# A change to a kernel

A Trainium2 kernel in raw Bass. Each change is traced through the code before it is run; then its result is given, and at the end why.

## The inputs

From the reference program:

~~~python
D_MODEL = 1024
BATCH = 1
SEQ = 512
DEPTH = 1
GRID_W = 64
CTX_LEN = 256
RET_HEADS = 4
RET_DK = D_MODEL // RET_HEADS
RET_DV = 2 * D_MODEL // RET_HEADS
RET_CHUNK = 128
DIFF_DH = 64
DIFF_HEADS = D_MODEL // (2 * DIFF_DH)
DIFF_DV = 2 * DIFF_DH
Q_BLOCK = 128
N_EXPERTS = 32
TOP_K = 4
D_FF = D_MODEL
SWIGLU_LIMIT = 7.0
SWIGLU_ALPHA = 1.702
MOE_BLOCK = 128
ROPE_BASE = 10000.0
EPS = 1e-6
RET_QK_W = RET_HEADS * RET_DK
RET_V_W = RET_HEADS * RET_DV
DIFF_QK_W = DIFF_HEADS * 2 * DIFF_DH
DIFF_V_W = DIFF_HEADS * DIFF_DV
IN_SPLITS = (RET_QK_W, RET_QK_W, RET_V_W, RET_V_W, DIFF_QK_W, DIFF_QK_W, DIFF_V_W, D_MODEL, D_MODEL)
IN_COLS = sum(IN_SPLITS)
kernel_name = "hybrid_retention_diffattn_moe_dit_block"
_drawn_inputs = setup_inputs
def setup_inputs(seed: int = 0) -> dict:
    key = jax.random.key(seed)
    ks = jax.random.split(key, 32)
    f32 = jnp.float32
    nrm = lambda k, shape, s: jax.random.normal(k, shape, f32) * s
    decay_base = jnp.asarray(np.log(2.0 ** (5 + np.arange(RET_HEADS)) - 1.0), f32)
    return {
        "x": nrm(ks[0], (BATCH, SEQ, D_MODEL), 1.0),
        "c": nrm(ks[1], (BATCH, D_MODEL), 1.0),
        "ctx": nrm(ks[2], (BATCH, CTX_LEN, D_MODEL), 1.0),
        "c_ctx": nrm(ks[3], (D_MODEL,), 1.0),
        "norm1_g": 1.0 + nrm(ks[4], (DEPTH, D_MODEL), 0.1),
        "norm2_g": 1.0 + nrm(ks[5], (DEPTH, D_MODEL), 0.1),
        "w_mod": nrm(ks[6], (DEPTH, D_MODEL, 6 * D_MODEL), 0.5 * D_MODEL ** -0.5),
        "b_mod": nrm(ks[7], (DEPTH, 6 * D_MODEL), 0.02),
        "w_in": nrm(ks[8], (DEPTH, D_MODEL, IN_COLS), D_MODEL ** -0.5),
        "ret_decay_logit": decay_base[None, None, :] + nrm(ks[9], (DEPTH, 2, RET_HEADS), 0.1),
        "ret_norm_g": 1.0 + nrm(ks[10], (DEPTH, RET_HEADS, RET_DV), 0.1),
        "diff_q_norm_g": 1.0 + nrm(ks[11], (DEPTH, DIFF_DH), 0.1),
        "diff_k_norm_g": 1.0 + nrm(ks[12], (DEPTH, DIFF_DH), 0.1),
        "diff_lambda": nrm(ks[13], (DEPTH, 4, DIFF_DH), 0.1),
        "diff_norm_g": 1.0 + nrm(ks[14], (DEPTH, DIFF_DV), 0.1),
        "w_br_ret": nrm(ks[15], (DEPTH, RET_V_W, D_MODEL), RET_V_W ** -0.5),
        "w_br_diff": nrm(ks[16], (DEPTH, DIFF_V_W, D_MODEL), DIFF_V_W ** -0.5),
        "w_out": nrm(ks[17], (DEPTH, D_MODEL, D_MODEL), D_MODEL ** -0.5),
        "router_w": nrm(ks[18], (DEPTH, D_MODEL, N_EXPERTS), D_MODEL ** -0.5),
        "router_b": nrm(ks[19], (DEPTH, N_EXPERTS), 0.01),
        "exp_w1": nrm(ks[20], (DEPTH, N_EXPERTS, D_MODEL, 2 * D_FF), D_MODEL ** -0.5),
        "exp_b1": nrm(ks[21], (DEPTH, N_EXPERTS, 2 * D_FF), 0.02),
        "exp_w2": nrm(ks[22], (DEPTH, N_EXPERTS, D_FF, D_MODEL), D_FF ** -0.5),
        "exp_b2": nrm(ks[23], (DEPTH, N_EXPERTS, D_MODEL), 0.02),
    }
def setup_inputs(seed=0):
    import zlib
    import numpy as np
    out = dict(_drawn_inputs(seed))
    spreads = {}
    factors = {'ret_norm_g': 3.147,
     'diff_q_norm_g': 5.822,
     'diff_k_norm_g': 6.012,
     'diff_lambda': 8.0,
     'diff_norm_g': 2.776,
     'router_b': 4.099,
     'exp_b1': 8.0,
     'exp_b2': 8.0}
    for name, (base, spread) in spreads.items():
        noise = np.random.default_rng([zlib.crc32(name.encode()), seed]).standard_normal(out[name].shape)
        drawn = base * np.exp(spread * noise) if base else spread * noise
        out[name] = __import__('jax').numpy.asarray(drawn.astype(out[name].dtype))
    for name, factor in factors.items():
        out[name] = (out[name] * factor).astype(out[name].dtype)
    return out
~~~

## The kernel

This version passes the check below. Parts that the changes do not touch are left out, as marked.

~~~python
import math
from contextlib import ExitStack
import concourse.bass as bass
from concourse import mybir
F32 = mybir.dt.float32
F32R = mybir.dt.float32r
BF16 = mybir.dt.bfloat16
I32 = mybir.dt.int32
U32 = mybir.dt.uint32
ALU = mybir.AluOpType
ACT = mybir.ActivationFunctionType
AX = mybir.AxisListType
P = 128
# ... lines 14 to 16 left out
LT = L // P
# ... lines 18 to 20 left out
TT = T // P
COL = 512
KH = 4
NRAW = 2
# ... lines 25 to 32 stand in the diff
GRID_W = 64
GRID_H = L // GRID_W
DH = 64
HG = 4
GROUPS = 2
N_EXPERTS = 32
TOP_K = 4
# ... lines 40 to 44 left out
H = P // 2
SLOTS_H = L // H
FULL, REST = divmod(L * TOP_K, (SLOTS_H - 1) * H + 1)
OVER = FULL * (SLOTS_H - 2) + max(0, (REST - 1) // H - 1)
MAX_BLOCKS = N_EXPERTS + OVER
# ... lines 50 to 75 left out
MOE0, MOE_N = OUT0 + 4, 12
FIRST = 8
FIRST_DOWN, LAST_DOWN = (0, 1, 2), (3,)
C_ID = 0
C_TRI = C_ID + P
C_WIN = C_TRI + P
WIN = 2 * L - P
C_ROPE_R = C_WIN + WIN
# ... lines 84 to 90 left out
N_CONST = C_EYE3 + N_EXPERTS
# ... lines 92 to 100 left out
A_XN = 4096
A_GFB, A_GAB, A_A2B, A_SH2B = 8192, 9216, 10240, 11264
A_H2T = 0
A_HT = 12288
A_BSRC = 2048
A_GAP = 13312
# ... lines 107 to 113 stand in the diff
QK_BANKS = (1, 2, 3, 4)
def extra_k_bank(h):
    return 1 if h else 0
# ... lines 117 to 139 left out
def chunk(i, j):
    return j if isinstance(i, int) and i == 0 else i * MOE_N - (MOE_N - FIRST) + j
def rounds(i, j):
    first = (j if isinstance(i, int) and i == 0 else j - (MOE_N - FIRST)) % ERAW
    before = (first < MOD_SLOTS) + (first + MOD_SLOTS < MOD_N) + (first in OUT_RAW[::3])
    if isinstance(i, int) and i == 0:
# ... lines 146 to 149 left out
def raw_slot(i, j):
    return j % ERAW if isinstance(i, int) and i == 0 else (j - (MOE_N - FIRST)) % ERAW
# ... lines 152 to 171 left out
def build(nc, a, scratch):
    mod_d, h2_d, list_d, acc_d, accr_d = scratch
    ctx = ExitStack()
    with ctx:
# ... lines 176 to 179 left out
        cst = sb("cst", [P, N_CONST])
        raw_at = (nc.sbuf_base + 31) // 32 * 32
        raw = sb("raw", [P, RSLOTS, KH, COL])
        piece_parts = nc.alloc_sbuf_tensor_at("piece_parts", [P, 2, D], F32R, offset=raw_at + 4 * 2 * KH * COL)
        whi = sb("whi", [P, NSPL, KH, COL], F32R)
        wlo = sb("wlo", [P, NSPL, KH, COL], F32R)
# ... lines 186 to 189 left out
        ar_at = (nc.sbuf_base + 31) // 32 * 32
        ar = sb("ar", [P, A_WORDS])
        v_high = nc.alloc_sbuf_tensor_at("v_high", [P, TT, DV], F32R, offset=ar_at + 4 * A_V)
        v_low = nc.alloc_sbuf_tensor_at("v_low", [P, TT, DV], F32R, offset=ar_at + 4 * A_RAWQK)
# ... lines 194 to 199 stand in the diff
        ones = sb("ones", [P, 16])
        ss = sb("ss", [P, 16])
        sm = sb("sm", [P, 16])
        rs = sb("rs", [P, 16])
        rs2 = sb("rs2", [P, 8])
        half = sb("half", [P, 16])
# ... lines 206 to 211 left out
        nmx = sb("nmx", [P, 2, 2])
# ... lines 213 to 216 left out
        def F(off, *shape):
            n = 1
            for s in shape:
                n *= s
            v = ar[:, off:off + n]
            if len(shape) == 1:
                return v
            names = "abc"[:len(shape)]
            return v.rearrange("p (%s) -> p %s" % (" ".join(names), " ".join(names)),
                               **{names[k]: shape[k] for k in range(len(shape) - 1)})
        ps = ctx.enter_context(nc.psum_tensor("ps", [P, 8, 512], F32))
        psf = ps[:, :, :].rearrange("p b n -> p (b n)")
        ident = cst[:, C_ID:C_ID + P]
# ... lines 230 to 244 left out
        e_hi = sem("e_hi")
        e_lo = sem("e_lo")
        e_used = sem("e_used")
# ... lines 248 to 323 left out
        n2_done = sem("n2_done")
# ... lines 325 to 338 left out
        listed = sem("listed")
# ... lines 340 to 343 left out
        gathered = sem("gathered")
# ... lines 345 to 349 left out
        cur_ready = sem("cur_ready")
# ... lines 351 to 356 left out
        glu_done = sem("glu_done")
# ... lines 358 to 374 left out
        bias_lo = sem("bias_lo")
        stored = sem("stored")
        gate_buf = [F(A_TMP, 2, COL)[:, c % 2, :] for c in range(KC)] + [F(A_OY + c % 7 * COL, COL) for c in range(KC)]
        hh = [h[:, :, :].rearrange("p a b -> p (a b)").rearrange("p (s k n) -> p s k n", s=3, k=KH) for h in (hhi, hlo)]
        bias = [hh[0][:, 2, q, :] for q in range(2)]
        sel, sel2, fold = (hh[0][:, 2, 2, k * P:(k + 1) * P] for k in range(3))
        bias2 = hh[0][:, 2, 3, :]
        low_bank = [hh[1][H:P, 2, k, :] for k in range(KH)]
        low_banks = hh[1][H:P, 2, :, :]
        out_w = [[w[:, 0:KC, L:T], v[:, 0], v[:, 1], w[:, 0:KH, 0:L]] for w, v in ((hhi, whi), (hlo, wlo))]
# ... lines 385 to 387 left out
        mod_hl = [(yhi[:, :, :], ylo[:, :, :]), (whi[:, 1], wlo[:, 1]), mod_h, (yhi[:, :, :], ylo[:, :, :])]
        crow = F(A_XT, P)[0:2 * KC, :]
        piece = raw[:, 2, :, :].rearrange("p k n -> p (k n)").rearrange("p (a n) -> p a n", a=2)
        piece_acc, piece_b = (raw[:, 3, 2 * k:2 * k + 2, :].rearrange("p k n -> p (k n)") for k in range(2))
# ... lines 392 to 399 stand in the diff
        count_i = sb("count_i", [1, 2], I32)
        cur = sb("cur", [P, 2], I32)
        cur_of = [sb(f"cur{k}", [P, 2], I32) for k in range(2)]
        nxt = sb("nxt", [P, 2], I32)
        half_rows = sb("half_rows", [P, 2], I32)
        soon = sb("soon", [P, 2], I32)
        lamt = F(A_GAP, 4, DH)
        linit = F(A_GAP + 4 * DH, N_EXPERTS, 2).bitcast(I32)
        lgt = F(A_GAP + 4 * DH + 2 * N_EXPERTS, 4, 8)
        lgx = F(A_GAP + 4 * DH + 2 * N_EXPERTS + 32, 8)
        rt = [A_RT]
# ... lines 411 to 422 left out
        gate = R(LT, TOP_K)
        gsum = R(LT, 2)
        logit = R(LT, N_EXPERTS)
        onehot = R(LT * TOP_K, N_EXPERTS)
        mask3 = R(LT, N_EXPERTS)
        slot = R(LT * TOP_K)
        junk32 = R(N_EXPERTS)
        lrow = R(LT * TOP_K).bitcast(I32)
        lval = R(LT * TOP_K, 2).bitcast(I32)
# ... lines 432 to 435 left out
        slots_i = F(A_SLOTS + P, P).bitcast(I32)
        earlier = F(A_SLOTS + 2 * P, LT, N_EXPERTS)
        place1 = F(A_SLOTS + 3 * P, LT, 2)
        first = F(A_SLOTS + 3 * P + 2 * LT, 2, 2)
# ... lines 440 to 446 stand in the diff
        b2 = F(A_GAB, COL)
        q_high, k_high = yhi[:, 2:4, :], ylo[:, 2:4, :]
        ret_q, ret_k = F(A_QT, 2, L), F(A_KT, 2, T)
# ... lines 450 to 456 left out
        def _(sp):
            def load(src, base, per, i, j, cols=COL):
                m = base - RET0 + j - NRAW + 1
                if isinstance(i, int) and per * i + base - RET0 + j < NRAW:
# ... lines 461 to 466 left out
                if cols != COL:
                    dst = dst.rearrange("p k (s n) -> p (k s) n", n=cols)
# ... lines 469 to 474 left out
            sp.dma_start(cst[:, C_ID:C_ID + P], a["consts"][:, C_ID:C_ID + P]).then_inc(s_cvec, 16)
# ... lines 476 to 565 left out
            for t in range(LT):
                sp.dma_start(F(A_XN, LT, D)[:, t, :], a["x"][t * P:(t + 1) * P, :]).then_inc(s_x[t // 2], 16)
# ... lines 568 to 571 left out
            for r in range(4):
                sp.dma_start(F(A_BSRC, D)[32 * r:32 * r + 32, :], a["exp_b1"][:, r // 2 * D:(r // 2 + 1) * D]).then_inc(b_loaded, 16)
            def one(e):
                return slice(e, e + 1) if isinstance(e, int) else bass.ds(e, 1)
            def load_w1(e, i, j):
# ... lines 577 to 581 left out
                sp.dma_start(e_raw[raw_slot(i, j)], a["exp_w1"][one(e), j * P:(j + 1) * P, :].rearrange(
                    "o p n -> p (o n)")).then_inc(e_loaded[raw_slot(i, j)], 16)
            def load_w2(e, i, j, k):
                sp.wait_ge(e_lo, chunk(i, j) - ERAW + 1)
                sp.dma_start(e_raw[raw_slot(i, j)].rearrange("p (a n) -> p a n", a=2),
                             a["exp_w2"][one(e), k * 2 * P:(k + 1) * 2 * P, :].rearrange(
                                 "o (a p) n -> p (o a) n", p=P)).then_inc(e_loaded[raw_slot(i, j)], 16)
            for j in range(RSLOTS - 1):
                load_w1(0, 0, j)
            for t in range(LT):
                sp.wait_ge(xn_done, 2 * t + 2)
                sp.dma_start(a["out"][t * P:(t + 1) * P, :], F(A_XN, LT, D)[:, t, :]).then_inc(stored, 16)
# ... lines 594 to 600 left out
                sp.wait_ge(n2_done, t + 1)
# ... lines 602 to 622 left out
            end = sp.value_load(count_i[0:1, 1:2], min_val=N_EXPERTS - 1, max_val=MAX_BLOCKS - 1)
# ... lines 624 to 629 left out
            sp.wait_ge(stored, 16 * LT)
        @block.gpsimd
        def _(pool):
# ... lines 633 to 668 left out
            for k in range(3):
                if k == 2:
                    pool.wait_ge(hi_made, 1)
                    pool.dma_start(cst[:, P:N_CONST], a["consts"][:, P:N_CONST]).then_inc(s_const, 16)
# ... lines 673 to 712 left out
            def list_tile(t, k0=0, k1=TOP_K):
                pool.wait_ge(route_ready, t + 1)
                for n in range(t * TOP_K + k0, t * TOP_K + k1):
                    pool.indirect_dma_start(list_d, bass.IndirectOffsetOnAxis(ap=lrow[:, n:n + 1], axis=0),
                                            lval[:, n, :], None).then_inc(listed, 16)
            def gather(rows, half=False):
                pool.indirect_dma_start(F(A_XG, D)[0:H] if half else F(A_XG, D), None, h2_d,
                                        bass.IndirectOffsetOnAxis(ap=rows, axis=0),
                                        bounds_check=L - 1, oob_is_err=False).then_inc(gathered, 16)
# ... lines 722 to 733 left out
            pool.tensor_copy(cur_of[0][:, :], firsti[:, 0, :]).then_inc(cur_ready, 1)
            pool.wait_ge(xt_turned, 2)
            pool.wait_ge(gathered, 16)
            gather(firsti[:, 1, 0:1])
            pool.wait_ge(listed, 16 * LT * TOP_K)
# ... lines 739 to 753 left out
            def next_gather(i, place2, made, half):
                pool.wait_ge(xt_turned, i * 2 + 4)
                pool.wait_ge(gathered, i * 16 + 32)
# ... lines 757 to 762 left out
            def rows_of(i, place, half, buf):
# ... lines 764 to 767 left out
                if buf is None:
                    if not isinstance(i, int) or i > FIRST_LATE:
                        pool.tensor_copy(cur[0:H, :], soon[0:H, :]).then_inc(cur_ready, 1)
                        pool.wait_ge(cur_ready, i)
# ... lines 772 to 775 left out
                else:
                    pool.tensor_copy(cur_of[buf][0:m, :], entries(place, half)).then_inc(cur_ready, 1)
# ... lines 778 to 796 left out
            pool.wait_ge(stored, 16 * LT)
# ... lines 798 to 806 left out
            end = pool.value_load(count_i[0:1, 1:2], min_val=N_EXPERTS - 1, max_val=MAX_BLOCKS - 1)
            halves = a["out"].rearrange("t (c n) -> (t c) n", c=2)
            def last_rows():
                pool.wait_ge(pool_m, end * 2 + 1)
# ... lines 811 to 815 left out
                pool.wait_ge(pool_m, end * 2 + 3)
                pool.wait_ge(gathered, n_items * 16 + 32)
                hold()
                for c in range(2):
                    pool.wait_ge(half_out, c + 1)
                    if c == 0:
                        pool.wait_ge(y_added, end * 16)
# ... lines 823 to 828 left out
        def _(act):
            def hi(base, per, i, j):
# ... lines 831 to 834 left out
                act.activation(whi[:, j % NSPL, :, :], raw[:, s, :, :], ACT.Copy).then_inc(hi_made, 1)
# ... lines 836 to 845 left out
            def x_keep(t):
                for q in range(2):
                    act.wait_ge(x_turned, 2 * t + q + 1 + (2 if t >= LT else 0))
                    act.activation(F(A_XT, KC, T)[:, 4 * q:4 * q + 4, t * P:(t + 1) * P],
                                   ps[:, 4 + 2 * (t % 2) + q, :].rearrange("p (c n) -> p c n", c=4),
                                   ACT.Copy).then_inc(x_kept, 1)
# ... lines 852 to 854 left out
            def mod_high(j):
# ... lines 856 to 858 left out
                act.activation(mod_hl[j - PLAIN][0], mod_slot[j % MOD_SLOTS], ACT.Copy).then_inc(mod_hi, 1)
# ... lines 860 to 919 left out
            def k_out(h):
                raw_out(2)
                raw_out(3)
                act.activation(F(A_KT, 2, T)[:, :, L:T], ps[:, extra_k_bank(h), :].rearrange("p (c n) -> p c n", c=2),
                               ACT.Copy).then_inc(qk_out, 1)
            def tile_out(n, bank):
                act.activation(rawt[:, n % TT, :], ps[:, bank, :], ACT.Copy).then_inc(q_raw, 1)
# ... lines 927 to 947 left out
            for h in range(RET_HEADS):
# ... lines 949 to 954 left out
                act.activation(q_high, ret_q, ACT.Copy).then_inc(qk_out, 1)
                act.activation(k_high, ret_k[:, :, 0:L], ACT.Copy).then_inc(qk_out, 1)
                act.activation(k_ctx[:, :, :], ret_k[:, :, L:T], ACT.Copy).then_inc(qk_out, 1)
                hi(*DIFF, b + 2)
                for t in range(TT):
                    tile_end(b, DONE_HEAD * h, t, TT)
                    act.activation(v_high[:, t, :], ps[:, V_BANKS[t], :], ACT.Copy).then_inc(v_hi, 1)
# ... lines 962 to 1005 left out
            def merged_high(c):
# ... lines 1007 to 1011 left out
                act.activation(mhi[c], F(A_ACC, KC, L)[:, c, :], ACT.Copy, scale=0.5).then_inc(m_hi, 1)
            for g in range(GROUPS):
                b = K_AT[g]
                def turned_q(n):
# ... lines 1016 to 1018 left out
                    act.activation(dst, ps[:, TURN_BANKS[g][n % 2], :].rearrange("p (c n) -> p c n", c=HG),
                                   ACT.Copy).then_inc(q_out, 1)
# ... lines 1021 to 1026 left out
                def turned_out(u, hf):
                    k0, k1 = TURN_CUTS[hf]
                    act.wait_ge(at_turned, at(g, 2 * NU, 2 * u + hf + 1))
                    act.activation(F(A_AT, 2, T)[:, u % 2, k0:k1], psf[:, TURN0:TURN0 + k1 - k0],
                                   ACT.Copy).then_inc(at_out, 1)
# ... lines 1032 to 1050 left out
                for n, t in enumerate(V_SEQ[g]):
                    tile_end(b + 2, DONE_V[g], n, TT)
                    act.activation(F(A_DV, TT, 512)[:, t, :], ps[:, K_BANKS[g][t], :],
                                   ACT.Copy).then_inc(dv_out, 1)
# ... lines 1055 to 1088 left out
            def out_high(k):
# ... lines 1090 to 1097 left out
                act.activation(out_w[0][k], out_raw(k), ACT.Copy).then_inc(hi_made, 1)
# ... lines 1099 to 1108 left out
            def row_squares(t):
# ... lines 1110 to 1112 left out
                act.activation(F(A_TH, D), F(A_XN, LT, D)[:, t, :], ACT.Square,
# ... lines 1114 to 1118 left out
            def x_columns(t, q):
# ... lines 1120 to 1122 left out
                act.wait_ge(h2_turned, n + 1)
                act.activation(F(A_H2T, 2, KC, P)[:, t % 2, 4 * q:4 * q + 4, :],
                               ps[:, n, :].rearrange("p (c n) -> p c n", c=4), ACT.Copy).then_inc(h2_out, 1)
# ... lines 1126 to 1136 stand in the diff
                m = H if half else P
                for q in range(2):
                    act.wait_ge(xt_turned, n * 2 + q + 1)
                    act.activation(xthi[:, 4 * q:4 * q + 4, 0:m],
                                   ps[:, q, 0:4 * m].rearrange("p (c n) -> p c n", c=4), ACT.Copy).then_inc(xt_hi, 1)
            def one_hot(to, i):
                e = i if isinstance(i, int) and i < 2 else act.value_load(
                    items_i[0:1, bass.ds(i + ITEMS, 1)], min_val=0, max_val=N_EXPERTS - 1)
                col = slice(C_EYE3 + e, C_EYE3 + e + 1) if isinstance(e, int) else bass.ds(e + C_EYE3, 1)
                return act.activation(to, cst[:, col].broadcast_to((P, P)), ACT.Copy)
            def write_sel(i):
                if not (isinstance(i, int) and i == 0):
                    act.wait_ge(sel_used, i)
                one_hot(sel, i).then_inc(sel_ready, 1)
            def write_sel2(i):
                if not (isinstance(i, int) and i == 0):
                    act.wait_ge(sel2_used, i)
                one_hot(sel2, i).then_inc(sel2_ready, 1)
            def glu(i):
                act.wait_ge(e_used, chunk(i, FIRST - 1) + 1)
                act.activation(F(A_GS, D), psf[:, 2 * COL:4 * COL], ACT.Silu, scale=ALPHA).then_inc(glu_done, 1)
            def glu_half(n):
                act.wait_ge(up_full, n * 2 + 1)
                act.activation(F(A_GS, D)[0:H], psf[0:H, 2 * COL:4 * COL], ACT.Silu, scale=ALPHA).then_inc(glu_done, 1)
            def act_high(i, half, halves=(0, 1)):
                m = H if half else P
                for hf in halves:
                    act.wait_ge(act_turned, i * 2 + hf + 1)
                    act.activation(acthi[:, 4 * hf:4 * hf + 4, 0:m],
                                   ps[:, act_bank(i, hf), 0:4 * m].rearrange("p (c n) -> p c n", c=4),
                                   ACT.Copy, scale=1.0 / ALPHA).then_inc(act_hi, 1)
            def lower_up(i):
                act.wait_ge(e_used, chunk(i, FIRST - 1) + 1)
                for c in range(2):
                    act.activation(low_banks[:, 2 * c:2 * c + 2, :], ps[H:P, 2 + 2 * c:4 + 2 * c, :],
                                   ACT.Copy).then_inc(up_low, 1)
            def lower_y(i):
# ... lines 1174 to 1200 stand in the diff
            row_squares(1)
            x_columns(0, 0)
            x_columns(0, 1)
# ... lines 1204 to 1215 left out
            hi_e(0, 0)
            hi_e(0, 1)
            act.wait_ge(b_loaded, 64)
            bsrc = F(A_BSRC, D)
            act.activation(bsrc[64:128, :], bsrc[64:128, :], ACT.Identity, bias=ones[64:128, 0:1]).then_inc(bias_hi, 1)
            act.wait_ge(bias_hi, 1)
            for q in range(2):
                act.activation(bias[q], bsrc[:, q * COL:(q + 1) * COL], ACT.Copy).then_inc(bias_hi, 1)
            write_sel(0)
            write_sel2(0)
            hi_e(0, 2)
            x_high(0)
# ... lines 1228 to 1238 stand in the diff
                hi_e(1, j)
            act.activation(fold[H:P, 0:H], ident[H:P, H:P], ACT.Copy).then_inc(ones_made, 1)
            act.activation(fold[H:P, H:P], ident[H:P, 0:H], ACT.Copy).then_inc(ones_made, 1)
            act.sem_inc(y_out, 1)
            act.sem_inc(y_low, WIDE)
            write_sel(1)
# ... lines 1245 to 1253 left out
            end = act.value_load(count_i[0:1, 1:2], min_val=N_EXPERTS - 1, max_val=MAX_BLOCKS - 1)
            def last_high():
                write_sel2(end)
                act_high(end, True, (0,))
                hi_e(end + 1, AHEAD)
                lower_y(end - 1)
                act_high(end, True, (1,))
                hi_e(end + 1, AHEAD + 1)
                for c in range(2):
                    act.wait_ge(half_summed, c + 1)
                    act.activation(low_bank[2 + c], ps[H:P, 2 + c, :], ACT.Copy).then_inc(half_low, 1)
            extra_blocks(act, n_items, lambda i: item(i, True, True, True, True, i - WIDE), last_high)
        @block.vector
        def _(dve):
# ... lines 1268 to 1287 left out
            cols = ct[:, :, :].rearrange("p a k -> p k a")
            st.did(V.tensor_copy(c4[:, :, 0:2], cols))
            st.wait()
            V.tensor_tensor(c4[:, :, 2:4], cols, c4[:, :, 0:2].bitcast(F32), ALU.subtract).then_inc(c_made, 1)
# ... lines 1292 to 1758 left out
            def scale_rows(t, c0=0, c1=2):
                cols = slice(c0 * COL, c1 * COL)
                dve.wait_ge(xn_done, 2 * t + c1)
                tl.did(V.tensor_tensor(ht[t][:, cols], xn[:, t, cols], F(A_A2B, D)[:, cols], ALU.mult))
            def shift_rows(t):
                dve.wait_ge(n2_rstd, t + 1)
                tl.wait()
                V.scalar_tensor_tensor(out=ht[t], in0=ht[t], scalar=rs[:, t:t + 1], in1=F(A_SH2B, D),
                                       op0=ALU.mult, op1=ALU.add).then_inc(n2_done, 1)
# ... lines 1768 to 1803 left out
            def gates_of(t):
                n0, n1 = t * TOP_K, (t + 1) * TOP_K
# ... lines 1806 to 1809 left out
                tl.did(V.tensor_copy(lval[:, n0:n1, 0:1],
                                     cst[:, C_TOK + t:C_TOK + t + 1].unsqueeze(1).broadcast_to((P, TOP_K, 1))))
                tl.wait()
                tl.did(V.tensor_tensor(prod, of_tile(onehot, t),
                                       lvf[:, n0:n1, 1:2].broadcast_to((P, TOP_K, N_EXPERTS)), ALU.mult))
# ... lines 1815 to 1825 left out
            def place(t):
                n0, n1 = t * TOP_K, (t + 1) * TOP_K
                dve.wait_ge(dense_ready, t + 1)
                tl.did(V.tensor_tensor(prod, of_tile(onehot, t),
                                       ps[:, 2 * t, 64:96].unsqueeze(1).broadcast_to((P, TOP_K, N_EXPERTS)), ALU.mult))
# ... lines 1831 to 1833 left out
                V.scalar_tensor_tensor(out=lrow[:, n0:n1], in0=slot[:, n0:n1], scalar=float(N_EXPERTS),
                                       in1=topf[:, t, 0:TOP_K], op0=ALU.mult, op1=ALU.add).then_inc(route_ready, 1)
            def lo_e(i, j):
# ... lines 1837 to 1843 stand in the diff
            tl.did(V.tensor_copy(dense[:, :, 0:1], ones[:, 0:LT].unsqueeze(2)))
            tl.did(V.tensor_copy(dense[:, :, 1:2], cst[:, C_TOK:C_TOK + LT].unsqueeze(2)))
            tl.did(V.tensor_scalar(pad[:, 0:1], cst[:, C_TOK:C_TOK + 1], float(L), None, ALU.add))
            tl.did(V.tensor_scalar(pad[:, 1:2], cst[:, C_TOK:C_TOK + 1], -1.0, float(-L), ALU.mult, ALU.add))
# ... lines 1848 to 1852 left out
            tl.did(V.tensor_scalar(first_key, cst[0:E, C_EXP:C_EXP + 1], -65536.0, 131072.0, ALU.mult, ALU.add))
            tl.did(V.tensor_scalar(first_row, iota[0:E], -65536.0, 131072.0, ALU.mult, ALU.add))
            tl.did(V.tensor_scalar(key_add, cst[0:E, C_EXP:C_EXP + 1], -1.0, float(E - 1), ALU.mult, ALU.add))
            tl.did(V.tensor_scalar(row_add, iota[0:E], -1.0, float(E - 1), ALU.mult, ALU.add))
            tl.did(V.tensor_scalar(small[0:E, 10:11], ones[0:E, 0:1], float(E), None, ALU.mult))
# ... lines 1858 to 1950 left out
            def x_low(n, half=False):
                m, to = (H, xthi[:, :, H:P]) if half else (P, xtlo)
                for q in range(2):
                    dve.wait_ge(xt_hi, n * 2 + q + 1)
                    V.tensor_tensor(to[:, 4 * q:4 * q + 4, :], ps[:, q, 0:4 * m].rearrange("p (c n) -> p c n", c=4),
                                    xthi[:, 4 * q:4 * q + 4, 0:m].bitcast(F32), ALU.subtract).then_inc(xt_lo, 1)
            gs, ac = F(A_GS, D), F(A_AC, D)
            def activate(i, between):
                dve.wait_ge(e_used, chunk(i, FIRST - 1) + 1)
                V.tensor_scalar(ac, psf[:, 4 * COL:6 * COL], 1.0 - LIMIT, 1.0 + LIMIT, ALU.max,
                                ALU.min).then_inc(moe_step, 1)
                between()
                dve.wait_ge(glu_done, i + 1)
                dve.wait_ge(moe_step, i + 1)
                V.scalar_tensor_tensor(out=ac, in0=gs, scalar=GLU_TOP, in1=ac, op0=ALU.min,
                                       op1=ALU.mult).then_inc(act_done, 1)
            def activate_half(i, n, between):
                dve.wait_ge(up_full, n * 2 + 2)
                V.tensor_scalar(ac[0:H], psf[0:H, 4 * COL:6 * COL], 1.0 - LIMIT, 1.0 + LIMIT, ALU.max,
                                ALU.min).then_inc(moe_step, 1)
                between()
                dve.wait_ge(glu_done, i + 1)
                dve.wait_ge(moe_step, i + 1)
                V.scalar_tensor_tensor(out=ac[0:H], in0=gs[0:H], scalar=GLU_TOP, in1=ac[0:H], op0=ALU.min,
                                       op1=ALU.mult).then_inc(act_done, 1)
# ... lines 1976 to 1984 left out
            def give_y(i, last, buf):
                dve.wait_ge(cur_ready, i + 1)
                if not isinstance(i, int) or i:
                    dve.wait_ge(y_added, i * 16)
                dve.wait_ge(e_used, last + 1)
                V.scalar_tensor_tensor(out=F(A_Y, D), in0=psf[:, 6 * COL:8 * COL],
                                       scalar=cur_of[buf][:, 1:2].bitcast(F32), in1=F(A_GFB, D), op0=ALU.mult,
                                       op1=ALU.mult).then_inc(y_out, 1)
            def give_half(i, n, buf):
                dve.wait_ge(cur_ready, i + 1)
                if buf is not None:
                    dve.wait_ge(y_added, i * 16)
                dve.wait_ge(y_full, n)
                scale = (cur if buf is None else cur_of[buf])[0:H, 1:2].bitcast(F32)
# ... lines 1999 to 2023 stand in the diff
            x_low(0)
            for j in range(1, KH):
                lo_e(0, j)
            dve.wait_ge(ones_made, 5)
            dve.wait_ge(bias_hi, 3)
            for q in range(2):
                V.scalar_tensor_tensor(out=bias[q], in0=bias[q].bitcast(F32), scalar=low_rows[:, 0:1],
                                       in1=F(A_BSRC, D)[:, q * COL:(q + 1) * COL], op0=ALU.mult,
                                       op1=ALU.add).then_inc(bias_lo, 1)
# ... lines 2033 to 2035 left out
            for j in range(KH, FIRST):
                lo_e(0, j)
            for j in range(LT - 2):
                lo_e(1, j)
            activate(0, lambda: None)
            x_low(1)
            for j in range(LT - 2, AHEAD):
                lo_e(1, j)
# ... lines 2044 to 2050 left out
            dve.wait_ge(items_ready, 2)
            n_items = dve.value_load(count_i[0:1, 0:1], min_val=N_EXPERTS, max_val=MAX_BLOCKS)
            end = dve.value_load(count_i[0:1, 1:2], min_val=N_EXPERTS - 1, max_val=MAX_BLOCKS - 1)
            def last_low():
# ... lines 2055 to 2061 stand in the diff
                    dve.wait_ge(half_full, c + 1)
                    V.scalar_tensor_tensor(out=gs[0:H, c * COL:(c + 1) * COL], in0=ps[0:H, 2 + c, :],
                                           scalar=soon[0:H, 1:2].bitcast(F32), in1=F(A_GFB, D)[0:H, c * COL:(c + 1) * COL],
                                           op0=ALU.mult, op1=ALU.mult).then_inc(half_out, 1)
            extra_blocks(dve, n_items, lambda i: item(i, True, True, True, True, None, i - WIDE, i - 1), last_low)
        @block.tensor
        def _(pe):
# ... lines 2069 to 2072 left out
            def proj_tokens(base, per, i, j0, tiles, bank, ready=None, half=None, xh=None, xl=None,
# ... lines 2074 to 2076 left out
                for kh in range(2):
# ... lines 2078 to 2085 left out
                    for kq, t in order:
# ... lines 2087 to 2090 left out
                        wh, wl = whi[:, j % NSPL, kq, :], wlo[:, j % NSPL, kq, :]
# ... lines 2092 to 2102 left out
            def branch(base, per, i, j0, done, ready, bank, free=None):
                for jj in range(2):
# ... lines 2105 to 2108 left out
                    for f, kq in order:
# ... lines 2110 to 2113 left out
                        wh = whi[:, j % NSPL, kq, f * P:(f + 1) * P]
                        wl = wlo[:, j % NSPL, kq, f * P:(f + 1) * P]
# ... lines 2116 to 2121 left out
            def gates(j0, bank, ready, between=None):
                for kh in range(2):
# ... lines 2124 to 2127 left out
                    for kq, f in order:
# ... lines 2129 to 2131 left out
                        wh = whi[:, j % NSPL, kq, f * P:(f + 1) * P]
                        wl = wlo[:, j % NSPL, kq, f * P:(f + 1) * P]
# ... lines 2134 to 2195 left out
            def head_qk(h, s):
# ... lines 2197 to 2199 left out
                for kk in range(KC):
# ... lines 2201 to 2211 left out
                    for c in range(2):
                        wh, wl = sh[:, kk, c * P:(c + 1) * P], sl[:, kk, c * P:(c + 1) * P]
                        o = ps[:, QK_BANKS[2 * s + c], :]
                        first, end = kk == 0, kk == KC - 1
# ... lines 2216 to 2432 left out
            def out_part(t, c, kh):
# ... lines 2434 to 2436 left out
                for kq in range(KH):
                    kk = KH * kh + kq
                    o = ps[:, 2 * t + c, :]
                    wh, wl = out_columns(out_w[0], k, kq), out_columns(out_w[1], k, kq)
# ... lines 2441 to 2548 left out
            mm(ps[0:1, 3, 6 * E:6 * E + 1], n_more, ones[0:E, 0:1], True, True).then_inc(route_step, 1)
# ... lines 2550 to 2555 left out
            def turn_x(half=False):
                m = H if half else P
                for q in range(2):
                    for c in range(4):
                        k = 4 * q + c
                        last = pe.transpose(ps[:, q, c * m:(c + 1) * m], F(A_XG, D)[0:m, k * P:(k + 1) * P],
                                            ident[0:m, 0:m])
                    last.then_inc(xt_turned, 1)
            def turn_act(i, half=False):
                m = H if half else P
                if isinstance(i, int) and i == 0:
                    keep_busy(4, act_bank(i, 0))
                pe.wait_ge(act_done, i + 1)
                for hf in range(2):
                    if not (isinstance(i, int) and i == 0):
# ... lines 2571 to 2573 left out
                    for c in range(4):
                        last = pe.transpose(ps[:, act_bank(i, hf), c * m:(c + 1) * m],
                                            F(A_AC, 2, COL)[0:m, hf, c * P:(c + 1) * P], ident[0:m, 0:m])
# ... lines 2577 to 2581 left out
            def up(i, half=False, between=None):
                pe.wait_ge(e_lo, chunk(i, 0) + 1)
                late = isinstance(i, int) and i == 0
                for kk in range(KC):
                    if kk:
                        pe.wait_ge(e_lo, chunk(i, kk) + 1)
                    if late and kk == KH:
                        pe.wait_ge(xt_lo, 2)
                        pe.wait_ge(bias_lo, 2)
# ... lines 2591 to 2597 stand in the diff
                            last = mm(o, xtlo[:, kk, :], wh, False, kk == KC - 1)
                    last.then_inc(e_used, 1)
                    if kk == KH:
                        pe.wait_ge(sel_ready, i + 1)
                        hold()
                        for b in range(4):
                            last = add_bias(sel, ps[:, 2 + b, :], b // 2, bias[b % 2], half)
# ... lines 2605 to 2614 stand in the diff
                    last = mm(o, actlo[:, kk, :], wh, False, kk == KC - 1)
                return last
            def down(i, at_i, half, chunks):
                if 0 in chunks:
                    pe.wait_ge(act_lo, i * 2 + 2)
                    pe.wait_ge(y_out, i + 1)
                    if isinstance(i, int) and i == 0:
                        pe.wait_ge(b2_lo, 1)
                for k in chunks:
                    j = FIRST + k
# ... lines 2625 to 2631 stand in the diff
                        hold()
                        for c in range(2):
                            last = add_bias(sel2, ps[:, 6 + c, :], c, bias2, half)
                        last.then_inc(sel2_used, 1)
# ... lines 2636 to 2647 left out
                last.then_inc(y_full, 1)
            def item(i, half_b, half_a, half, half_n, n=None, n_b=None):
                if not (isinstance(i, int) and i == 1):
# ... lines 2651 to 2657 stand in the diff
                pe.wait_ge(act_lo, i * 2)
                if half_n:
                    hold()
                turn_x(half_n)
# ... lines 2662 to 2672 left out
            pe.wait_ge(gathered, 16)
# ... lines 2674 to 2677 left out
            pe.wait_ge(gathered, 32)
# ... lines 2679 to 2691 left out
            end = pe.value_load(count_i[0:1, 1:2], min_val=N_EXPERTS - 1, max_val=MAX_BLOCKS - 1)
            def last_down():
                down(end - 1, end, True, LAST_DOWN)
                turn_act(end, True)
                for k, c in ((0, 0), (0, 1), (1, 0), (1, 1), (2, 0), (3, 0), (2, 1), (3, 1)):
                    if c == 0:
                        if k % 2 == 0:
# ... lines 2699 to 2705 stand in the diff
                        if c == 0:
                            pe.wait_ge(sel2_ready, end + 1)
                            hold()
                        add_bias(sel2, ps[:, 2 + c, :], c, bias2, True)
                    if (k, c) == (0, 1):
                        fold_y(end)
# ... lines 2712 to 2726 left out
def constants(np):
# ... lines 2728 to 2731 left out
    c[:, C_WIN:C_WIN + WIN] = np.arange(WIN)[None, :] - (L - P) - p[:, None]
# ... lines 2733 to 2780 left out
~~~

## The check

Each version is built for the chip and then run in the instruction-level simulator with its race detector on. The run must end, and the outputs must be finite and agree with the reference within bounds. A version can fail by a data race, a semaphore race, a deadlock, NaN or inf, wrong values, a read of memory that it has not written, or a refusal by the build. The simulator fills memory that was never written with NaN and refuses most reads of bytes that still belong to an earlier tile. The race detector takes semaphore waits and drains, with what follows from them, as order. Queue order serves between TensorE's matmuls and transposes, except in the row-tile case below; on another engine it does not order a compute instruction's write after an earlier compute instruction's read, whatever the distance. It also counts as data races, when nothing orders them, two engines on one PSUM bank and 32-partition quadrant, reads included; two matmuls from different row tiles of one tiling mode into one bank and quadrant; and two Pool instructions in which different Q7 cores both read or both write the same 16 partitions, the cores being counted from each operand's start partition. A wait on an engine's compute instruction covers its earlier compute instructions. Most reads of SBUF or PSUM bytes last written under another tensor's name are refused, padding included.

## Change 1, to the kernel above

~~~diff
--- before.py
+++ after.py
@@ -25,8 +25,9 @@
 RSLOTS = 4
 NSPL = 2
 ERAW = 6
-ESPL = 4
+ESPL = 6
 AHEAD = 2
+TURNED_AT, GIVE_AT = 5, 7
 RET_HEADS = 4
 DK = D // RET_HEADS
 DV = 2 * D // RET_HEADS
@@ -107,7 +108,8 @@
 A_RT = 15872
 A_EW = 10240
 A_PICK, A_SLOTS = 14336, 15360
-A_XG, A_Y, A_GS, A_TH, A_AC = 0, 1024, 2048, 3072, 9216
+A_XG, A_Y, A_GS, A_TH, A_AC = 0, 1024, 14848, 3072, 9216
+A_SPLIT = (A_XN, A_BSRC), (A_XN + 2048, A_RT)
 MOD_A = 2 * D // COL
 V_BANKS = (5, 6, 7, 0, 1, 2)
 G_BANKS = (3, 4, 5, 6)
@@ -194,6 +196,8 @@
         q_low = nc.alloc_sbuf_tensor_at("q_low", [P, 2, L], F32R, offset=ar_at + 4 * A_QT)
         k_low = nc.alloc_sbuf_tensor_at("k_low", [P, 2, T], F32R, offset=ar_at + 4 * A_KT)
         k_ctx = nc.alloc_sbuf_tensor_at("k_ctx", [P, 2, C], F32R, offset=ar_at + 4 * (A_TMP + 2 * L))
+        e_more = [[nc.alloc_sbuf_tensor_at(f"e_more{w}{k}", [P, KH, COL], F32R, offset=ar_at + 4 * A_SPLIT[w][k])
+                   for k in range(2)] for w in range(2)]
         ct = sb("ct", [P, 2, KC])
         mcols = sb("mcols", [P, 5, KC])
         c4 = sb("c4", [P, KC, 4], F32R)
@@ -392,8 +396,8 @@
         e_raw = [raw[:, k, :, :] for k in range(RSLOTS)] + [F(A_EW + k * KH * COL, KH, COL) for k in range(2)]
         flat = lambda v: v.rearrange("p k n -> p (k n)")
         e_raw = [flat(v) for v in e_raw]
-        e_whi = [flat(v) for v in (whi[:, 0, :, :], whi[:, 1, :, :], hh[0][:, 0], hh[0][:, 1])]
-        e_wlo = [flat(v) for v in (wlo[:, 0, :, :], wlo[:, 1, :, :], hh[1][:, 0], hh[1][:, 1])]
+        e_whi = [flat(v) for v in (whi[:, 0, :, :], whi[:, 1, :, :], hh[0][:, 0], hh[0][:, 1], *(m[:, :, :] for m in e_more[0]))]
+        e_wlo = [flat(v) for v in (wlo[:, 0, :, :], wlo[:, 1, :, :], hh[1][:, 0], hh[1][:, 1], *(m[:, :, :] for m in e_more[1]))]
         mhi = [yhi[:, c, :] if c < KH else hhi[:, c, 0:L] for c in range(KC)]
         mlo = [ylo[:, c, :] if c < KH else hlo[:, c, 0:L] for c in range(KC)]
         items_i = sb("items_i", [1, 2 * ITEMS], I32)
@@ -440,7 +444,7 @@
         pad = F(A_SLOTS + 3 * P + 2 * LT + 4, 4)
         pick = F(A_PICK, LT, 2, P)
         list_half = F(A_PICK, SLOTS_H * N_EXPERTS, 2)[0:H].bitcast(I32)
-        list_wide = F(A_PICK + 2 * SLOTS_H * N_EXPERTS, N_EXPERTS, 2).bitcast(I32)
+        list_wide = cst[:, C_WIN:C_WIN + 2 * N_EXPERTS].rearrange("p (e w) -> p e w", w=2).bitcast(I32)
         prod = F(A_SLOTS + P, TOP_K, N_EXPERTS)
         ht = [F(A_HT, 2, D)[:, 0, :], F(A_HT, 2, D)[:, 1, :]] + [
             raw[:, RSLOTS - 1, :, :].rearrange("p k n -> p (k n)")[:, k * D:(k + 1) * D] for k in range(2)]
@@ -1126,11 +1130,16 @@
             def hi_e(i, j):
                 if isinstance(i, int) and i == 0 and j < ESPL:
                     act.wait_ge(tile_done, DONE_OUT + 2 * LT)
+                    if j == KH:
+                        act.wait_ge(n2_done, LT)
+                        act.wait_ge(stored, 16 * LT)
+                    if j == KH + 1:
+                        act.wait_ge(bias_lo, 2)
                 else:
                     act.wait_ge(e_used, chunk(i, j) - ESPL + 1)
                 s = raw_slot(i, j)
                 act.wait_ge(e_loaded[s], rounds(i, j) * 16 + 16)
-                act.activation(e_whi[j % ESPL], e_raw[s], ACT.Copy).then_inc(e_hi, 1)
+                act.activation(e_whi[s], e_raw[s], ACT.Copy).then_inc(e_hi, 1)
             xthi = yhi[:, 0:2, :].rearrange("p a (k n) -> p (a k) n", n=P)
             acthi = ylo[:, 0:2, :].rearrange("p a (k n) -> p (a k) n", n=P)
             def x_high(n, half=False):
@@ -1174,27 +1183,26 @@
                 act.wait_ge(e_used, chunk(i + 1, MOE_N - 1) + 1)
                 act.activation(low_banks[:, 0:2, :], ps[H:P, 6:8, :], ACT.Copy).then_inc(y_low, 1)
             def item(i, half_b, half_a, half, half_n, n=None):
-                for j in range(AHEAD, ESPL):
+                for j in range(AHEAD, TURNED_AT):
                     hi_e(i, j)
-                if not (isinstance(i, int) and i == 1):
-                    write_sel2(i - 1)
                 if half_b:
                     lower_y(i - 2)
                 act_high(i - 1, half_a)
-                for j in range(ESPL, MOE_N - 1):
+                if not (isinstance(i, int) and i == 1):
+                    write_sel2(i - 1)
+                for j in range(TURNED_AT, MOE_N):
                     hi_e(i, j)
-                write_sel(i + 1)
                 if half:
                     lower_up(i)
-                    hi_e(i, MOE_N - 1)
                     x_high(i + 1, half_n)
+                    hi_e(i + 1, 0)
                     glu_half(n)
                 else:
                     glu(i)
-                    hi_e(i, MOE_N - 1)
+                    hi_e(i + 1, 0)
                     x_high(i + 1, half_n)
-                for j in range(AHEAD):
-                    hi_e(i + 1, j)
+                write_sel(i + 1)
+                hi_e(i + 1, 1)
             def item_at(i):
                 item(i, *(narrow(i + d) for d in range(-2, 2)), nth(i))
             row_squares(0)
@@ -1228,11 +1236,12 @@
             hi_e(0, 3)
             act.wait_ge(b2_loaded, 64)
             act.activation(bias2, b2, ACT.Copy).then_inc(b2_hi, 1)
-            for j in range(ESPL, FIRST):
+            for j in range(KH, FIRST):
                 hi_e(0, j)
             for j in range(LT - 2):
                 hi_e(1, j)
-            act.activation(junk32[:, 0:1], ones[:, 0:1], ACT.Silu)
+            act.activation(nmx[:, 0, 0:1], ones[:, 0:1], ACT.Silu)
+            act.wait_ge(gathered, 32)
             glu(0)
             x_high(1)
             for j in range(LT - 2, AHEAD):
@@ -1837,7 +1846,9 @@
                 s = raw_slot(i, j)
                 dve.wait_ge(e_hi, chunk(i, j) + 1)
                 dve.wait_ge(e_loaded[s], rounds(i, j) * 16 + 16)
-                V.tensor_tensor(e_wlo[j % ESPL], e_raw[s], e_whi[j % ESPL].bitcast(F32),
+                if isinstance(i, int) and i == 0 and j == KH + 1:
+                    dve.wait_ge(listed, 16 * LT * TOP_K)
+                V.tensor_tensor(e_wlo[s], e_raw[s], e_whi[s].bitcast(F32),
                                 ALU.subtract).then_inc(e_lo, 1)
             dve.wait_ge(ones_made, 2)
             tl.did(V.tensor_copy(slots1, slots_i))
@@ -1999,25 +2010,25 @@
                 V.scalar_tensor_tensor(out=F(A_Y, D)[0:H], in0=psf[0:H, 6 * COL:8 * COL], scalar=scale,
                                        in1=F(A_GFB, D)[0:H], op0=ALU.mult, op1=ALU.mult).then_inc(y_out, 1)
             def item(i, half_b, half_a, half, half_n, buf_b, n=None, n_b=None):
-                for j in range(AHEAD, ESPL):
+                for j in range(AHEAD, TURNED_AT):
                     lo_e(i, j)
                 act_low(i - 1, half_a)
+                for j in range(TURNED_AT, GIVE_AT):
+                    lo_e(i, j)
                 if half_b:
                     give_half(i - 2, n_b, buf_b)
                 elif not isinstance(i, int) or i > 1:
                     give_y(i - 2, chunk(i - 1, MOE_N - 1), buf_b)
-                for j in range(ESPL, MOE_N - 1):
+                for j in range(GIVE_AT, MOE_N):
                     lo_e(i, j)
                 if half:
-                    lo_e(i, MOE_N - 1)
                     x_low(i + 1, half_n)
-                    activate_half(i, n, lambda: lo_e(i + 1, 0))
+                    lo_e(i + 1, 0)
+                    activate_half(i, n, lambda: lo_e(i + 1, 1))
+                else:
+                    activate(i, lambda: lo_e(i + 1, 0))
+                    x_low(i + 1, half_n)
                     lo_e(i + 1, 1)
-                else:
-                    activate(i, lambda: lo_e(i, MOE_N - 1))
-                    x_low(i + 1, half_n)
-                    for j in range(AHEAD):
-                        lo_e(i + 1, j)
             def item_at(i):
                 item(i, *(narrow(i + d) for d in range(-2, 2)), i % 2 if i < N_EXPERTS else None, nth(i),
                      nth(i - 2) + 1 + WIDE)
@@ -2055,7 +2066,7 @@
                 act_low(end, True, (0,))
                 act_low(end, True, (1,))
                 give_half(end - 1, end, None)
-                for j in range(AHEAD, ESPL):
+                for j in range(AHEAD, MOE_N - FIRST):
                     lo_e(end + 1, j)
                 dve.wait_ge(pool_m, end * 2 + 1)
                 for c in range(2):
@@ -2591,7 +2602,7 @@
                     for b in range(4):
                         o = ps[:, 2 + b, :]
                         cols = slice(b * COL, (b + 1) * COL)
-                        wh, wl = e_whi[kk % ESPL][:, cols], e_wlo[kk % ESPL][:, cols]
+                        wh, wl = e_whi[raw_slot(i, kk)][:, cols], e_wlo[raw_slot(i, kk)][:, cols]
                         mm(o, xthi[:, kk, :], wh, kk == 0, False)
                         last = mm(o, xthi[:, kk, :], wl, False, half and kk == KC - 1)
                         if not half:
@@ -2605,10 +2616,10 @@
                         last.then_inc(sel_used, 1)
                     if between:
                         between(kk)
-            def down_chunk(j, kk, o, c, half):
+            def down_chunk(s, kk, o, c, half):
                 q = kk % 2
                 cols = slice(q * D + c * COL, q * D + (c + 1) * COL)
-                wh, wl = e_whi[j % ESPL][:, cols], e_wlo[j % ESPL][:, cols]
+                wh, wl = e_whi[s][:, cols], e_wlo[s][:, cols]
                 mm(o, acthi[:, kk, :], wh, kk == 0, False)
                 last = mm(o, acthi[:, kk, :], wl, False, half and kk == KC - 1)
                 if not half:
@@ -2625,7 +2636,7 @@
                     pe.wait_ge(e_lo, chunk(at_i, j) + 1)
                     for q in range(2):
                         for c in range(2):
-                            last = down_chunk(j, 2 * k + q, ps[:, 6 + c, :], c, half)
+                            last = down_chunk(raw_slot(at_i, j), 2 * k + q, ps[:, 6 + c, :], c, half)
                     last.then_inc(e_used, 1)
                     if k == 0:
                         pe.wait_ge(sel2_ready, i + 1)
@@ -2651,7 +2662,7 @@
                     down(i - 2, i - 1, half_b, LAST_DOWN)
                     turn_act(i - 1, half_a)
                 def fold_before(kk):
-                    if half_b and kk == 1:
+                    if half_b and kk == 2:
                         fold_y(n_b)
                 up(i, half, fold_before)
                 pe.wait_ge(gathered, i * 16 + 32)
@@ -2699,7 +2710,7 @@
                             pe.wait_ge(act_lo, end * 2 + k // 2 + 1)
                         pe.wait_ge(e_lo, chunk(end + 1, k) + 1)
                     for q in range(2):
-                        last = down_chunk(k, 2 * k + q, ps[:, 2 + c, :], c, True)
+                        last = down_chunk(raw_slot(end + 1, k), 2 * k + q, ps[:, 2 + c, :], c, True)
                     if k == MOE_N - FIRST - 1:
                         last.then_inc(half_summed, 1)
                     if k == 0:
~~~

### Trace

1. The diff, hunk by hunk.
- Constants: `ESPL` 4 to 6; new `TURNED_AT, GIVE_AT = 5, 7`.
- `A_GS` 2048 to 14848; new `A_SPLIT = (A_XN, A_BSRC), (A_XN + 2048, A_RT)`.
- `e_more`: four F32R aliases [P, 4, 512] in `ar`, appended to `e_whi`, `e_wlo`.
- `list_wide` moves from `ar` to `cst[:, C_WIN:C_WIN + 64]`.
- `hi_e`: waits on `n2_done`, `stored`, `bias_lo`; slot index becomes `raw_slot`.
- ScalarE `item` reordered; prologue loop from `KH`; dummy Silu now writes `nmx`; wait `gathered >= 32` before `glu(0)`.
- `lo_e`: wait on `listed`; slot `raw_slot`. VectorE `item` reordered; `last_low` bound `MOE_N - FIRST`.
- TensorE: `up` and `down_chunk` use `raw_slot`; `fold_y` at `kk == 2`.

2. Word ranges in `ar`, 2048 words each: `e_whi[4]` 4096..6144, `e_whi[5]` 2048..4096, `e_wlo[4]` 6144..8192, `e_wlo[5]` 15872..17920. `gs` is 14848..15872. Does the last alias fit `ar`? `A_WORDS` is left out and cannot be compared. No new SBUF is allocated. All operands are SBUF and element aligned.

3. Slot indices. `chunk(0, j) = j`, `chunk(i, j) = 12i - 4 + j`. `raw_slot(0, j) = j % 6`, `raw_slot(i, j) = (j - 4) % 6`. Chunk (1,0) is 8, slot 2; (1,4) is 12, slot 0; (2,0) is 20, slot 2; (5,11) is 67, slot 1. The slot equals chunk % 6 throughout, so `e_used >= chunk - 6 + 1` names exactly the previous reader of that slot. Chunk 6 waits `e_used >= 1`, reader of slot 0. ScalarE, VectorE, `up`, `down` and `last_down` all use the same index; `last_down` uses (end+1, 0..3), slots 2..5, and `MOE_N - FIRST = 4` keeps the old bound in `last_low`. The mapping agrees on three engines.

4. Slot 4 over `xn` (4096..8192). Printed readers of `xn`: the SP stores (`stored`), `scale_rows`, `row_squares`. `hi_e(0, 4)` waits `n2_done >= 4` and `stored >= 64`. `shift_rows` follows `scale_rows` on VectorE, so the first wait covers those reads, and its `n2_rstd` wait carries the squares. `lo_e(0, 4)` writes 6144..8192 after `e_hi >= 5`, and inherits both. After the new writes nothing printed reads `xn`.

5. `e_whi[5]` over `A_BSRC` (2048..3072) and `A_TH` (3072..4096). `hi_e(0, 5)` waits `bias_lo >= 2`, incremented by the VectorE reads of `F(A_BSRC, D)`, which wait `bias_hi >= 3`, covering the ScalarE reads. Can the wait be met? VectorE needs `hi_e(0, 1..3)` and `bias_hi`, all issued by ScalarE before `hi_e(0, 4)`. The `ones_made >= 5` increments are left out and are unchanged. `A_TH` is written by `row_squares` before `n2_done >= 4`. This range is ordered.

6. `e_wlo[5]` over the routing area `A_RT`: `gate`, `gsum`, `logit`, `onehot`, `mask3`, `slot`, `junk32`, `lrow`, `lval`. `lo_e(0, 5)` waits `listed >= 16 * 4 * 4 = 256`, the completion of the 16 scatters that read `lrow` and `lval`. These follow `route_ready` 1..4 from `place(t)`, so earlier VectorE reads are covered. The dummy Silu into `junk32` would have landed in this range; it now writes `nmx[:, 0, 0:1]`, a separate tensor last used in left-out attention lines. Are other `R(...)` buffers read after `listed`? Lines 411 to 422 and 432 to 435 allocate more of them, and the routing lines 1858 to 1950 and 2441 to 2548 are left out; whether a reader there precedes `lo_e(0, 5)` by a wait cannot be seen.

7. `gs` at 14848..15872 overlaps `pick` (14336..15360), `list_half` (14336 + 512 = 14848 is its end, so no overlap), the old `list_wide` (moved), and `A_SLOTS` 15360 onward: `slots1`, `slots_i`, `prod`, `earlier`, `place1`, `first` (15752), `pad` (15756). First write: `glu(0)`, now behind `gathered >= 32`. The second gather, `gather(firsti[:, 1, 0:1])`, comes after `cur_of[0]` is copied from `firsti[:, 0, :]` with `cur_ready`. Does the wait cover that Pool copy? The gather is a DMA issued later on the Pool queue, and its completion is not the copy's completion. `glu(0)` also waits `e_used >= 8`, which follows `lo_e(0, 7)`, after `listed >= 256`; this orders `prod`, `slot` and `earlier` use. Where `firsti` lies, and whether row 1 is read again for item 1 in `rows_of`, is in left-out lines 411 to 439 and 764 to 777; no finding can rest on them. `gathered >= 32` is reachable: Pool's printed waits right before the second gather are `xt_turned >= 2` and `gathered >= 16`.

8. `list_wide` in `cst`. `WIN = 896`, so 64 words fit. The window constant is loaded under `s_const` and read in the early phases; the DMA that fills `list_wide` follows `listed >= 256`, long after. Writes and reads both use the name `cst`. The fill itself (739 to 753) is left out.

9. Liveness of a middle item, i = 3 (chunks 32..43). TensorE: down of item 1, chunk (2,11) = 31, then `turn_act(2)`, `up(3)` on 32..39, `turn_x`, down on 40..42.
- ScalarE `hi_e(3, 2..4)`, chunks 34..36, need `e_used >= 29..31`: chunks 28..30, the end of TensorE item 2. That end needs `sel2_ready` for item 1, written in ScalarE item 2. Met before `act_high(2)`.
- `write_sel2(2)` now follows `act_high(2)`; it waits `sel2_used >= 2`, given at k = 0 of down(1). TensorE needs it at chunk 40 only.
- `hi_e(3, 11)`, chunk 43, needs `e_used >= 38`, inside `up(3)`, which needs `sel_ready >= 4` at kk = 4; `write_sel(3)` was issued in item 2.
- `glu(3)` needs `e_used >= 40`; `hi_e(4, 0)` chunk 44 needs 39; `write_sel(4)` needs `sel_used >= 4` from `up(3)`.
- VectorE `give_y(1)` needs `e_used >= 32`; `give_half` needs `fold_y` after kk = 2, chunk 34, whose low part is already made. `down(2)` waits `y_out >= 3`, given before `lo_e(3, 7)`.
No cycle appears. Chunk order on `e_hi` and `e_lo` stays ascending in both branches, so counts keep their meaning.

10. PSUM neighbours. `fold_y` moves one chunk later on banks 6 and 7, guarded by `y_low` and `y_full`, partly in left-out lines. In the full branch `activate(i)` reads banks 4, 5 on VectorE while `glu` reads 2, 3; `x_high` and `x_low` on banks 0, 1 are ordered by `xt_hi`. `write_sel(i + 1)` and `write_sel2` keep their `*_used` waits. Raw slot reuse keeps `e_lo >= chunk - ERAW + 1`, which follows `e_hi`.

11. Prologue and tail. `range(KH, FIRST)` equals the old range 4..7. `last_high` and `last_low` handle (end+1, 2..3) with `e_used` thresholds two lower than before, which can only be met sooner.

12. Weighing. No printed line shows a certain fault: slot indices agree, each new alias has a wait on its previous readers, and the item loop has no cycle. Possible faults, first met first: a leftover reader of the routing area under `e_wlo[5]` or of `first`/`pad` under the moved `gs`, a data race or refused read in lines left out; then the fit of 17920 words in `ar`. The riskiest new access is `lo_e(0, 5)` writing over `A_RT`, closed by `dve.wait_ge(listed, 16 * LT * TOP_K)`. The forecast is a pass, with a data race as the likeliest alternative.

Verdict before the run: it passes the check (chance of passing: 57 in 100).

### Result

The version failed with a data race.

~~~text
RaceCondition: Single-core race (core 0)
WRITE(ar) without proper synchronization with prior op READ(ar) which is Pool instruction #154, but this WRITE is only synchronized with Pool instructions through #140.
Prior Instruction I-1236 :  PL TensorCopy out=[dt.int32@cur0_set:[[2, 128], [1, 2]]] in=[dt.int32@ar_set+15752:[[17920, 128], [1, 2]]]  update:S[cur_ready]++1
Current Instruction I-3023 : ACT Activation wait:S[e_used]>=8 out=[dt.float32@ar_set+14848:[[17920, 128], [1, 1024]]] in=[dt.float32@ps_set+1024:[[4096, 128], [1, 1024]], 0, 1.702, 0] func=ActivationFunctionType.Silu  update:S[glu_done]++1
  F
~~~

## Trying a fix

Step 7 raised this gap. Pool #154 is the `cur_of[0]` copy reading `first` at 15752; ScalarE's I-3023 is `glu(0)` writing 14848..15872, ordered only through Pool #140. The moved `A_GS` set it off. The copy's own `cur_ready` count supplies the missing order.

~~~diff
--- before.py
+++ after.py
@@ -1243,4 +1243,5 @@
             act.activation(nmx[:, 0, 0:1], ones[:, 0:1], ACT.Silu)
             act.wait_ge(gathered, 32)
+            act.wait_ge(cur_ready, 1)
             glu(0)
             x_high(1)
~~~

`cur_ready` reaches 1 only when the Pool copy completes, so `glu(0)` then follows that read. No deadlock is added: the copy precedes the second gather on Pool, and ScalarE already waits for that gather. The remaining risk is another reader of `firsti[:, 1, :]` in the left-out Pool lines, likely only if item 1 also copies from it, or a hidden race under `e_wlo[5]`. A pass is more likely than not. Chance of passing: 66 in 100.

The patched version passed the check.

The run confirms the repair: the check passes, the race is gone, and no second fault shows; it was not run on a chip. The line cures the fault by ordering the write after the copy, and gives up no part of the change. The doubts about `firsti[:, 1, :]` and `e_wlo[5]`, which rested on left-out lines, came to nothing. Moving `first` out from under `gs` is another place to mend, untested.

## Why change 1 failed

The rule that decides is the check's: a write after another engine's compute read needs a wait or a drain, or what follows from one, that reaches the reading instruction or a later compute instruction of its engine. `gathered` counts DMA completions, and `e_used >= 8` does not carry the copy's completion either. At `A_GS` = 2048 the two ranges were disjoint, so no order was needed.

Whether this pair would go wrong on a chip is open: the Trainium skill, GPSIMD Engine Reference, says that completion of a Pool instruction gates whatever waits on its semaphore and does not hold back the next Pool instruction. A lost race would put Silu output into `cur_of[0]`, whose second column scales the result in `give_y`.

The trace in hindsight. Step 7 reached the pair and let it go: it placed `first` inside the new `gs`, but wrote "Where `firsti` lies ... is in left-out lines ...; no finding can rest on them." Some of the lines that it named as left out are printed, among them line 439, which defines `first`. The definition of `firsti` is left out, but `first` is printed with shape (2, 2), the shape that `firsti[:, 0, :]` and `firsti[:, 1, 0:1]` index, and the added `gathered >= 32` wait covers the gather that reads `firsti[:, 1, 0:1]`. Both pointed to `firsti` lying under `gs`, and the printed ScalarE prologue has no wait on `cur_ready`.

Step 12 wrote that "each new alias has a wait on its previous readers"; the moved `gs` over `first` had none that reached the copy. Step 12 listed a reader of `first` as possible but called `lo_e(0, 5)` the riskiest access and ranked a pass higher. That suspicion, and the fit of `ar`, came to nothing: the patched version keeps both and passes, and the row pitch 17920 in the message shows the fit.

To carry over. When a buffer is moved over memory that other engines read, list every reader and check that the new writer is ordered, by a wait or a drain or by what follows from one, after each reader's completion. The completion of a DMA issued later on the Pool queue does not by itself stand in for that of an earlier Pool `tensor_copy`.
